# A change to a kernel

A Trainium2 kernel in Tile. Each change is traced through the code before it is run; then its result is given, and at the end why.

## The inputs

From the reference program:

~~~python
D_MODEL = 1024
BATCH = 1
SEQ = 256
DEPTH = 2
HEAD_DIM = D_MODEL // 16
A_HEADS = 4
B_HEADS = 4
C_HEADS = 8
C_KV_HEADS = 2
DIFF_DK = HEAD_DIM // 2
DIFF_DV = HEAD_DIM
CMP_LEN = 32
CMP_STRIDE = 16
CMP_HIDDEN = 2 * HEAD_DIM
SLC_BLOCK = 64
SLC_TOPN = 16
NSA_WINDOW = 512
SWA_WINDOW = 128
QBLK = 128
N_EXPERTS = 8
TOP_K = 2
D_FF_EXPERT = 7 * D_MODEL // 2
D_FF_DENSE = 2816
MOE_BLK = 256
PLE_DIM = 256
LN_EPS = 1e-5
NEG_INF = -1e30
FORCE_SCORE = 1e9
DN_ALPHA = (2 * DEPTH) ** 0.25
DN_BETA = (8 * DEPTH) ** -0.25
N_DENSE = (DEPTH + 1) // 2
N_MOE = DEPTH // 2
PROJ_SIZES = (A_HEADS * HEAD_DIM, 6 * HEAD_DIM, 3 * A_HEADS,
              B_HEADS * 2 * DIFF_DK, B_HEADS * 2 * DIFF_DK, B_HEADS * DIFF_DV,
              C_HEADS * HEAD_DIM, C_KV_HEADS * HEAD_DIM, C_KV_HEADS * HEAD_DIM)
N_PROJ = sum(PROJ_SIZES)
kernel_name = 'hybrid_nsa_diff_swa_moe_deepnorm'
_drawn_inputs = setup_inputs
def setup_inputs(seed: int = 0) -> dict:
    key = jax.random.key(seed)
    keys = iter(jax.random.split(key, 32))
    def nrm(shape, scale):
        return jax.random.normal(next(keys), shape, jnp.float32) * scale
    D = D_MODEL
    return {
        'x': nrm((BATCH, SEQ, D), 1.0),
        'p': nrm((DEPTH, BATCH, SEQ, PLE_DIM), 1.0),
        'w_in': nrm((DEPTH, D, N_PROJ), D ** -0.5),
        'cmp_pos': nrm((DEPTH, 2, CMP_LEN, HEAD_DIM), 0.1),
        'cmp_w1': nrm((DEPTH, 2, CMP_LEN * HEAD_DIM, CMP_HIDDEN), (CMP_LEN * HEAD_DIM) ** -0.5),
        'cmp_w2': nrm((DEPTH, 2, CMP_HIDDEN, HEAD_DIM), CMP_HIDDEN ** -0.5),
        'diff_lambda': nrm((DEPTH, 4, DIFF_DK), 0.1),
        'diff_subln': 1.0 + nrm((DEPTH, DIFF_DV), 0.1),
        'sinks': nrm((DEPTH, C_HEADS), 1.0),
        'w_out': nrm((DEPTH, D, D), D ** -0.5 * DN_BETA),
        'ln1_g': 1.0 + nrm((DEPTH, D), 0.1),
        'ln1_b': nrm((DEPTH, D), 0.02),
        'ffn_w_gate': nrm((N_DENSE, D, D_FF_DENSE), D ** -0.5),
        'ffn_w_up': nrm((N_DENSE, D, D_FF_DENSE), D ** -0.5),
        'ffn_w_down': nrm((N_DENSE, D_FF_DENSE, D), D_FF_DENSE ** -0.5 * DN_BETA),
        'moe_router': nrm((N_MOE, D, N_EXPERTS), D ** -0.5),
        'moe_w_gate': nrm((N_MOE, N_EXPERTS, D, D_FF_EXPERT), D ** -0.5),
        'moe_w_up': nrm((N_MOE, N_EXPERTS, D, D_FF_EXPERT), D ** -0.5),
        'moe_w_down': nrm((N_MOE, N_EXPERTS, D_FF_EXPERT, D), D_FF_EXPERT ** -0.5 * DN_BETA),
        'ln2_g': 1.0 + nrm((DEPTH, D), 0.1),
        'ln2_b': nrm((DEPTH, D), 0.02),
        'ple_gate': nrm((DEPTH, D, D), D ** -0.5),
        'ple_proj': nrm((DEPTH, PLE_DIM, D), PLE_DIM ** -0.5 * DN_BETA),
        'ln3_g': 1.0 + nrm((DEPTH, D), 0.1),
        'ln3_b': nrm((DEPTH, D), 0.02),
    }
def setup_inputs(seed=0):
    import zlib
    import numpy as np
    out = dict(_drawn_inputs(seed))
    spreads = {}
    factors = {'cmp_pos': 4.46, 'diff_lambda': 4.611}
    for name, (base, spread) in spreads.items():
        noise = np.random.default_rng([zlib.crc32(name.encode()), seed]).standard_normal(out[name].shape)
        drawn = base * np.exp(spread * noise) if base else spread * noise
        out[name] = __import__('jax').numpy.asarray(drawn.astype(out[name].dtype))
    for name, factor in factors.items():
        out[name] = (out[name] * factor).astype(out[name].dtype)
    return out
~~~

## The kernel

This version passes the check below. Parts that the changes do not touch are left out, as marked.

~~~python
import math
from contextlib import ExitStack
import concourse.bass as bass
import concourse.tile as tile
from concourse import mybir
from concourse._compat import with_exitstack
F32 = mybir.dt.float32
F32R = mybir.dt.float32r
BF16 = mybir.dt.bfloat16
I32 = mybir.dt.int32
AF = mybir.ActivationFunctionType
OP = mybir.AluOpType
AX = mybir.AxisListType
DEPTH, T, D, P = 2, 256, 1024, 128
NB = T // P
KD = D // P
HD = 64
# ... lines 18 to 22 left out
BIG = 1e30
_S = [2.0 ** (-8.0 * i / 16) for i in range(1, 17)]
SLOPES_C, SLOPES_A, SLOPES_B = _S[:8], _S[8::2], _S[9::2]
GELU = 2.0 * math.sqrt(2.0 / math.pi)
def dram(t, offset, ap):
    return bass.AP(tensor=t.tensor, offset=t.offset + offset, ap=ap)
@with_exitstack
def tile_decoder_trunk(
    ctx: ExitStack, tc: tile.TileContext,
    x, p, w_in, cmp_pos, cmp_w1, cmp_w2, diff_lambda, diff_subln, sinks, w_out, ln1_g, ln1_b,
    ffn_w_gate, ffn_w_up, ffn_w_down, moe_router, moe_w_gate, moe_w_up, moe_w_down, ln2_g, ln2_b,
    ple_gate, ple_proj, ln3_g, ln3_b, out,
):
    nc = tc.nc
    const = ctx.enter_context(tc.tile_pool(name="const", bufs=1))
    ring = ctx.enter_context(tc.tile_pool(name="ring", bufs=6))
    spl = ctx.enter_context(tc.tile_pool(name="spl", bufs=1))
    act = ctx.enter_context(tc.tile_pool(name="act", bufs=1))
    small = ctx.enter_context(tc.tile_pool(name="small", bufs=6))
    psum = ctx.enter_context(tc.tile_pool(name="psum", bufs=1, space=bass.MemoryType.PSUM))
    phase = {}
    def open_phase(name):
        st = ExitStack()
        phase["pool"] = st.enter_context(tc.tile_pool(name=name, bufs=1))
        return st
# ... lines 48 to 54 stand in the diff
        return psum.tile(shape, dt, name="a", tag="a", bufs=4)
    def raw(parts, width):
        t = ring.tile([P, 2048], F32, name="raw", tag="raw")
        for dst, src in parts:
            nc.sync.dma_start(dst(t[:, :width]), src)
        return t[:, :width]
    def split_tiles():
        return (spl.tile([P, 2048], F32R, name="hi", tag="hi", bufs=3),
                spl.tile([P, 2048], F32R, name="lo", tag="lo", bufs=2))
    def split(hi, lo, src):
        nc.scalar.copy(hi, src)
        nc.vector.tensor_sub(lo, src, hi.bitcast(F32))
    def load_split(parts, width):
        t = raw(parts, width)
        hi, lo = split_tiles()
        split(hi[:, :width], lo[:, :width], t)
        return hi, lo
    def mm3(o, lh, ll, rh, rl, start, stop):
        nc.tensor.matmul(o, lh, rh, start=start, stop=False)
        nc.tensor.matmul(o, ll, rh, start=False, stop=False)
        nc.tensor.matmul(o, lh, rl, start=False, stop=stop)
    def w2k(shape=(P, 512), dt=F32):
        return ph(shape, "w2", dt, bufs=6)
    xt = []
    for b in range(NB):
        t = x_tile()
        nc.sync.dma_start(t, x[0, b * P:(b + 1) * P, :])
        xt.append(t)
    ip = const.tile([P, P], F32, name="ip", tag="ip")
    nc.gpsimd.iota(ip, pattern=[[1, P]], base=0, channel_multiplier=-1, allow_small_or_imprecise_dtypes=True)
    ident = const.tile([P, P], F32, name="ident", tag="ident")
    nc.vector.tensor_scalar(ident, ip, 0.0, None, op0=OP.is_equal)
    identb = const.tile([P, P], BF16, name="identb", tag="identb")
    nc.vector.tensor_copy(identb, ident)
    swap = const.tile([P, P], F32, name="swap", tag="swap")
    nc.vector.tensor_copy(swap[:, :HD], ident[:, HD:])
    nc.vector.tensor_copy(swap[:, HD:], ident[:, :HD])
    before = const.tile([P, P], BF16, name="before", tag="before")
    nc.vector.tensor_scalar(before, ip, 0.0, None, op0=OP.is_gt)
# ... lines 94 to 97 left out
    NA, NBB, NCC = 0, 4, 8
    dcmp = const.tile([P, NB, N_CMP], F32, name="dcmp", tag="dcmp")
    nc.gpsimd.iota(dcmp, pattern=[[P, NB], [-16, N_CMP]], base=-31, channel_multiplier=1,
                   allow_small_or_imprecise_dtypes=True)
    mcmp = const.tile([P, NB, N_CMP], F32, name="mcmp", tag="mcmp")
    nc.vector.tensor_scalar(mcmp, dcmp, 0.0, BIG, op0=OP.is_lt, op1=OP.mult)
# ... lines 104 to 107 left out
    nc.vector.tensor_scalar(any_cmp, dcmp[:, :, 0], 0.0, None, op0=OP.is_ge)
    hblk = const.tile([P, 4], F32, name="hblk", tag="hblk")
    nc.gpsimd.iota(hblk, pattern=[[-N_CMP, 4]], base=0, channel_multiplier=1, allow_small_or_imprecise_dtypes=True)
    hblk2 = const.tile([P, 4], F32, name="hblk2", tag="hblk2")
    nc.vector.tensor_scalar(hblk2, hblk, float(N_CMP), None, op0=OP.is_lt)
    nc.vector.scalar_tensor_tensor(hblk, hblk, 0.0, hblk2, op0=OP.is_ge, op1=OP.mult)
    slot_i = const.tile([P, P], F32, name="slot_i", tag="slot_i")
    nc.gpsimd.iota(slot_i, pattern=[[1, P]], base=0, channel_multiplier=0, allow_small_or_imprecise_dtypes=True)
    tie = const.tile([P, N_EXP, N_EXP], F32, name="tie", tag="tie")
    nc.gpsimd.iota(tie, pattern=[[1, N_EXP], [-1, N_EXP]], base=0, channel_multiplier=0,
                   allow_small_or_imprecise_dtypes=True)
# ... lines 119 to 122 left out
    sk = const.tile([P, DEPTH, 8], F32, name="sk", tag="sk")
    sub = const.tile([P, DEPTH, HD], F32, name="sub", tag="sub")
    pos = const.tile([HD, P], F32, name="pos", tag="pos")
    cw2 = const.tile([P, DEPTH, 2, P], F32, name="cw2", tag="cw2")
    rout = const.tile([P, KD, N_EXP], F32, name="rout", tag="rout")
    def load_small():
        nc.sync.dma_start(dl.rearrange("p a b c d -> p (a b c d)"), dram(diff_lambda, 0, [[0, P], [1, DEPTH * 128]]))
        nc.sync.dma_start(sk.rearrange("p a b -> p (a b)"), dram(sinks, 0, [[0, P], [1, DEPTH * 8]]))
        nc.sync.dma_start(sub.rearrange("p a b -> p (a b)"), dram(diff_subln, 0, [[0, P], [1, DEPTH * HD]]))
        nc.sync.dma_start(pos, dram(cmp_pos, 0, [[P, HD], [1, P]]))
        for s in range(2):
            nc.sync.dma_start(cw2[:, :, :, s * HD:(s + 1) * HD], cmp_w2.rearrange("l j k n -> k l j n"))
        nc.sync.dma_start(rout, moe_router[0].rearrange("(k p) e -> p k e", p=P))
    nlam = const.tile([P, DEPTH], F32, name="nlam", tag="nlam")
    nsk = const.tile([P, DEPTH, 8], F32, name="nsk", tag="nsk")
    posT = const.tile([P, HD], F32, name="posT", tag="posT")
    def prep_small():
        pr = small.tile([P, DEPTH, 2, 32], F32, name="pr", tag="pr", bufs=1)
        nc.vector.tensor_mul(pr, dl[:, :, :, 0, :], dl[:, :, :, 1, :])
        sm = small.tile([P, DEPTH, 2], F32, name="sm", tag="sm", bufs=1)
        nc.vector.tensor_reduce(sm, pr, axis=AX.X, op=OP.add)
        em = small.tile([P, DEPTH, 2], F32, name="em", tag="em", bufs=1)
        nc.scalar.activation(em, sm, AF.Exp)
        nc.vector.tensor_sub(nlam, em[:, :, 1], em[:, :, 0])
        for i in range(DEPTH):
            init = 0.8 - 0.6 * math.exp(-0.3 * i)
            nc.vector.tensor_scalar(nlam[:, i:i + 1], nlam[:, i:i + 1], -init, None, op0=OP.add)
            nc.vector.tensor_scalar(sub[:, i, :], sub[:, i, :], 1.0 - init, None, op0=OP.mult)
        nc.vector.tensor_scalar(nsk, sk, -1.0, None, op0=OP.mult)
        t = mbank([P, HD])
        nc.tensor.transpose(t, pos, ident[:HD, :HD])
# ... lines 154 to 161 stand in the diff
                c = (4 * g + k) * P
                nc.tensor.transpose(t[:, k, :], src[:, c:c + P], ident)
            s = slice(4 * g, 4 * g + 4)
            if want_f:
                nc.vector.tensor_copy(xf[:, s], t)
            if hl:
                split(xh[:, s], xl[:, s], t)
        return xf, xh, xl
    def layer_norm(y, mean_sum, g, bb):
        st = small.tile([P, 6], F32, name="st", tag="st")
# ... lines 172 to 182 stand in the diff
        nc.sync.dma_start(t[:, 0, :], dram(g, i * D, [[0, P], [1, D]]))
        nc.sync.dma_start(t[:, 1, :], dram(bb, i * D, [[0, P], [1, D]]))
        return t
    def res_ln(xb, acc, lnp):
        y = x_tile()
        ms = small.tile([P, 2], F32, name="ms", tag="ms")
        for n in range(2):
            s = slice(512 * n, 512 * n + 512)
            nc.vector.scalar_tensor_tensor(y[:, s], xb[:, s], ALPHA, acc[n], op0=OP.mult, op1=OP.add,
                                           accum_out=ms[:, n:n + 1])
# ... lines 193 to 212 stand in the diff
            n = sum(c for _, c in segs)
            parts, o = [], 0
            for c0, c in segs:
# ... lines 216 to 230 stand in the diff
        QC = [at([P, 4, P], f"QC{b}") for b in range(NB)]
        KB = at([P, 2, T], "KB")
        KC = at([P, T], "KC")
        KV = at([P, T], "KV")
        V = [at([P, 512], f"V{b}") for b in range(NB)]
        gate = [at([P, 12], f"gate{b}") for b in range(NB)]
# ... lines 237 to 299 stand in the diff
            nc.vector.tensor_copy(BL[j][:, :, 15], posT[:, (2 * i + j) * 16:(2 * i + j) * 16 + 16])
            for s in range(2):
                pr = slice(s * HD, s * HD + HD)
                v = (KV if s == j else sw)[pr].rearrange("p (n l s) -> p l n s", n=16, l=8, s=2)
# ... lines 304 to 310 stand in the diff
        hs = small.tile([P, 2, 16], F32, name="hs", tag="hs", bufs=2)
        nc.vector.tensor_copy(hs, ht)
        u = small.tile([P, 2, N_CMP], F32, name="u", tag="u", bufs=2)
        for j in range(2):
            nc.vector.tensor_scalar(u[:, j, :], hs[:, j, 0:15], hs[:, j, 15:16], None, op0=OP.add)
        q = small.tile([P, 2, N_CMP], F32, name="q", tag="q", bufs=2)
        nc.vector.tensor_mul(q, u, u)
        nc.vector.tensor_scalar(q, q, 0.044715, 1.0, op0=OP.mult, op1=OP.add)
        nc.vector.tensor_mul(q, q, u)
        nc.scalar.activation(q, q, AF.Exp, scale=-GELU)
# ... lines 321 to 398 stand in the diff
            t = small.tile([P, 4, N_CMP], F32, name="tc", tag="tc", bufs=2)
            mn = small.tile([P, 4], F32, name="mn", tag="mn")
            nc.vector.tensor_add(t, s, nbcmp[:, b])
            nc.vector.tensor_reduce(mn, t, axis=AX.X, op=OP.min)
            nc.vector.tensor_sub(t, t, mn[:, :, None].to_broadcast([P, 4, N_CMP]))
            nc.scalar.activation(t, t, AF.Exp, scale=-1.0)
            ls = small.tile([P, 4], F32, name="ls", tag="ls")
            nc.vector.tensor_reduce(ls, t, axis=AX.X, op=OP.add)
            nc.vector.reciprocal(ls, ls)
            nc.vector.scalar_tensor_tensor(ls, ls, any_cmp[:, b:b + 1], gate[b][:, 0:10:3], op0=OP.mult, op1=OP.mult)
            nc.vector.tensor_mul(t, t, ls[:, :, None].to_broadcast([P, 4, N_CMP]))
            tt = mbank([60, P])
            nc.tensor.transpose(tt, t.rearrange("p a b -> p (a b)"), ident)
# ... lines 412 to 470 stand in the diff
            else:
                r0 = 512 + (g - 2) * 128
                parts = [(v(s * HD, (s + 1) * HD),
                          w_out[i, r0 + 256 * s:r0 + 256 * s + 128, :].rearrange("(k p) n -> p k n", p=HD))
                         for s in range(2)]
            hi, lo = load_split(parts, 2048)
            for b in range(NB):
                for k in range(2):
# ... lines 479 to 487 stand in the diff
            t = mbank([P, 512])
            for k in range(KD):
                hi, lo = halves[k // 4]
                s = slice(512 * (k % 4), 512 * (k % 4) + 512)
                mm3(t, xh[:, k, :], xl[:, k, :], hi[:, s], lo[:, s], k == 0, k == KD - 1)
            ps.append(t)
        return ps
    def w512(w, c0):
        return [load_split([(lambda t: t.rearrange("p (k n) -> p k n", n=512),
                             w[512 * g:512 * g + 512, c0:c0 + 512].rearrange("(k p) n -> p k n", p=P))], 2048)
                for g in range(2)]
    def h_T(h):
        n = h.shape[1] // P
        t = mbank([P, n, P])
        for k in range(n):
            nc.tensor.transpose(t[:, k, :], h[:, k * P:(k + 1) * P], ident)
        hh = ph([P, n, P], "hh", F32R, bufs=2)
        hl = ph([P, n, P], "hl", F32R, bufs=2)
        split(hh, hl, t)
        return hh, hl
    def w_rows(w, r0):
        return load_split([(lambda t: t.rearrange("p (k n) -> p k n", n=D),
                            w[r0:r0 + 256, :].rearrange("(k p) n -> p k n", p=P))], 2048)
    def down(accs, hts, w, r0, nk, first, last):
        for g in range(nk // 2):
            hi, lo = w_rows(w, r0 + 256 * g)
            for acc, (hh, hl) in zip(accs, hts):
                for k in range(2):
                    for n in range(2):
                        s = slice(D * k + 512 * n, D * k + 512 * n + 512)
                        mm3(acc[n], hh[:, 2 * g + k, :], hl[:, 2 * g + k, :], hi[:, s], lo[:, s],
                            first and g == 0 and k == 0, last and g == nk // 2 - 1 and k == 1)
    def swiglu_h(g, u, n=512):
        s = w2k((P, n))
# ... lines 522 to 524 left out
    def ffn(xt, lnp):
        wg, wu, wd = ffn_w_gate[0], ffn_w_up[0], ffn_w_down[0]
        fctx = open_phase("ffn")
        xT = [to_T(xt[b], False) for b in range(NB)]
        accs = [[abank([P, 512]) for _ in range(2)] for _ in range(NB)]
# ... lines 530 to 553 left out
    def moe(xt, lnp):
        wg, wu, wd = moe_w_gate[0], moe_w_up[0], moe_w_down[0]
# ... lines 556 to 568 left out
        for b in range(NB):
# ... lines 570 to 587 left out
            nc.vector.scalar_tensor_tensor(tmp, s1, 1.0, L[:, b], op0=OP.mult, op1=OP.mult, accum_out=lv[:, 0:1])
            nc.vector.scalar_tensor_tensor(tmp, s2, 1.0, L[:, b], op0=OP.mult, op1=OP.mult, accum_out=lv[:, 1:2])
            nc.vector.tensor_sub(lv[:, 2:3], lv[:, 1:2], lv[:, 0:1])
            nc.scalar.activation(lv[:, 2:3], lv[:, 2:3], AF.Exp)
            nc.vector.tensor_scalar(lv[:, 3:4], lv[:, 2:3], 1.0, None, op0=OP.add)
            nc.vector.reciprocal(lv[:, 3:4], lv[:, 3:4])
            nc.vector.tensor_mul(lv[:, 2:3], lv[:, 2:3], lv[:, 3:4])
            nc.vector.tensor_scalar(s2, s2, lv[:, 2:3], None, op0=OP.mult)
            nc.vector.scalar_tensor_tensor(G[:, b], s1, lv[:, 3:4], s2, op0=OP.mult, op1=OP.add)
# ... lines 597 to 603 left out
        for b in range(NB):
            t = mbank([P, N_EXP])
            for bb in range(b):
                nc.tensor.matmul(t, ones_b, selb[:, bb], start=(bb == 0), stop=False)
            nc.tensor.matmul(t, before, selb[:, b], start=(b == 0), stop=True)
            off = mt([P, N_EXP], "off", bufs=2)
            nc.vector.tensor_scalar(off, sel[:, b], -1000.0, 1000.0, op0=OP.mult, op1=OP.add)
            nc.vector.tensor_add(slot[:, b], t, off)
        t = mbank([P, N_EXP])
# ... lines 613 to 618 left out
        xp = mt([P, NB, 3, D], "xp", BF16)
        f = []
        for b in range(NB):
            rem = x_tile()
            nc.scalar.copy(xp[:, b, 0, :], xt[b])
            nc.vector.tensor_sub(rem, xt[b], xp[:, b, 0, :])
            nc.scalar.copy(xp[:, b, 1, :], rem)
            nc.vector.tensor_sub(rem, rem, xp[:, b, 1, :])
            nc.scalar.copy(xp[:, b, 2, :], rem)
            t = mt([P, D], "f", bufs=2)
            nc.vector.memset(t, 0.0)
            f.append(t)
        def gather(e):
# ... lines 632 to 639 stand in the diff
                    c = (4 * g + k) * P
                    for b in range(NB):
                        for j in range(3):
                            nc.tensor.matmul(t[:, k, :], xp[:, b, j, c:c + P], oh[:, b, :],
                                             start=(b == 0 and j == 0), stop=(b == NB - 1 and j == 2))
                split(xh[:, 4 * g:4 * g + 4], xl[:, 4 * g:4 * g + 4], t)
            t = mbank([P, 3])
            for b in range(NB):
                nc.tensor.matmul(t, oh[:, b, :], Gp[:, b, e, :], start=(b == 0), stop=(b == NB - 1))
            gs = mt([P, 1], "gs", bufs=2)
            nc.vector.tensor_reduce(gs, t, axis=AX.X, op=OP.add)
            tb = mbank([P, NB, P], BF16)
# ... lines 652 to 655 left out
            return xh, xl, gs, ohT
        for e in range(N_EXP):
            xh, xl, gs, ohT = gather(e)
            acc = [abank([P, 512]) for _ in range(2)]
            for c in range(D_EXP // 512):
                ps = gate_up([w512(wg[e], 512 * c), w512(wu[e], 512 * c)], xh, xl)
                ht = h_T(swiglu_h(*ps))
                down([acc], [ht], wd[e], 512 * c, 4, c == 0, c == D_EXP // 512 - 1)
            yh = mt([P, D], "xf", F32R, bufs=2)
            yl = mt([P, D], "xf", F32R, bufs=2)
            for n in range(2):
                s = slice(512 * n, 512 * n + 512)
                nc.scalar.activation(yh[:, s], acc[n], AF.Copy, scale=gs)
                nc.vector.scalar_tensor_tensor(yl[:, s], acc[n], gs, yh[:, s].bitcast(F32), op0=OP.mult, op1=OP.subtract)
                for b in range(NB):
                    t = abank([P, 512])
# ... lines 672 to 674 left out
        full = nc.values_load(most_i[0:1, 0:1], min_val=0, max_val=T)
        with tc.If(full > P):
            with tc.For_i(0, N_EXP, 1) as e:
                def rows(w, r0, n, c0, m):
                    k = n // P
                    return raw([(lambda t: t.rearrange("p (k n) -> p k n", n=m),
                                 w[bass.ds(e, 1), r0:r0 + n, c0:c0 + m].rearrange("o (k p) n -> p (o k) n", p=P))],
                               k * m).rearrange("p (k n) -> p k n", n=m)
                oh = w2k([P, NB, P])
                sl = small.tile([P, NB, 1], F32, name="sl", tag="sl", bufs=1)
                ge = small.tile([P, NB, 1], F32, name="ge", tag="ge", bufs=1)
                nc.vector.tensor_scalar(sl, slot[:, :, bass.ds(e, 1)], -float(P), None, op0=OP.add)
# ... lines 687 to 707 left out
                acc = [abank([P, 512]) for _ in range(2)]
# ... lines 709 to 739 left out
        res = [res_ln(xt[b], [f[b][:, 0:512], f[b][:, 512:1024]], lnp) for b in range(NB)]
        mctx.close()
        return res
    def ple_pre(i):
# ... lines 744 to 754 left out
        hi, lo = w_rows(ple_proj[i], 0)
        res = []
# ... lines 757 to 766 left out
    def ple(i, xt, pp, lnp):
        xT = [to_T(xt[b], False) for b in range(NB)]
        acc = [[abank([P, 512]) for _ in range(2)] for _ in range(NB)]
        for g in range(4):
            hi, lo = w_rows(ple_gate[i], 256 * g)
# ... lines 772 to 777 left out
        res = []
        for b in range(NB):
            es = []
# ... lines 781 to 788 left out
    for i in range(DEPTH):
        xt = mixers(i, xt)
        lnp = load_ln(ln2_g, ln2_b, i)
        xt = ffn(xt, lnp) if i % 2 == 0 else moe(xt, lnp)
        pctx = open_phase(f"ple{i}")
        pp = ple_pre(i)
        xt = ple(i, xt, pp, load_ln(ln3_g, ln3_b, i))
# ... lines 796 to 802 left out
def kernel(**inputs):
# ... lines 804 to 809 left out
    arrays, args = {}, []
    for name in _INS:
        a = _np.ascontiguousarray(inputs[name])
        arrays[f"in_{name}_dram"] = a
        args.append(nc.dram_tensor(f"in_{name}_dram", a.shape, _mybir.dt.from_np(a.dtype), kind="ExternalInput").ap())
    for i, (shape, dtype) in enumerate(_OUTS):
        dt = _mybir.dt.from_np(_np.dtype(dtype))
        args.append(nc.dram_tensor(f"out_{i}_dram", shape, dt, kind="ExternalOutput").ap())
# ... lines 818 to 822 left out
~~~

## The check

Each version is built for the chip and then run in the instruction-level simulator with its race detector on. The run must end, and the outputs must be finite and agree with the reference within bounds. A version can fail by a data race, a semaphore race, a deadlock, NaN or inf, wrong values, a read of memory that it has not written, or a refusal by the build. The simulator fills memory that was never written with NaN and refuses most reads of bytes that still belong to an earlier tile. Tile gives a tile its slot at its first write; tiles of one tag take their slots in the order in which the code first writes them, while other ready work may be reordered; a deadlock over slots is found when the kernel is built.

## Change 1, to the kernel above

~~~diff
--- before.py
+++ after.py
@@ -48,7 +48,7 @@
     def ph(shape, tag, dt=F32, bufs=1):
         return phase["pool"].tile(list(shape), dt, name=tag, tag=tag, bufs=bufs)
     def x_tile():
-        return act.tile([P, D], F32, name="x", tag="x", bufs=5)
+        return act.tile([P, D], F32, name="x", tag="x", bufs=4)
     def mbank(shape, dt=F32):
         return psum.tile(shape, dt, name="m", tag="m", bufs=4)
     def abank(shape, dt=F32):
@@ -154,8 +154,8 @@
         nc.vector.tensor_copy(posT, t)
     def to_T(src, want_f, hl=True):
         xf = ph([P, KD, P], "xf", bufs=2) if want_f else None
-        xh = act.tile([P, KD, P], F32R, name="xh", tag="xh", bufs=2) if hl else None
-        xl = act.tile([P, KD, P], F32R, name="xl", tag="xl", bufs=2) if hl else None
+        xh = act.tile([P, KD, P], F32R, name="xh", tag="xh", bufs=4) if hl else None
+        xl = act.tile([P, KD, P], F32R, name="xl", tag="xl", bufs=4) if hl else None
         for g in range(2):
             t = mbank([P, 4, P])
             for k in range(4):
@@ -172,11 +172,12 @@
         nc.vector.tensor_scalar(st[:, 0:1], mean_sum[:, 0:1], mean_sum[:, 1:2], -1.0 / D, op0=OP.add, op1=OP.mult)
         z = x_tile()
         nc.scalar.activation(z, y, AF.Square, bias=st[:, 0:1], accum_out=st[:, 1:2])
+        nc.vector.scalar_tensor_tensor(y, y, st[:, 0:1], g, op0=OP.add, op1=OP.mult)
         nc.vector.tensor_scalar(st[:, 2:3], st[:, 1:2], 1.0 / D, EPS, op0=OP.mult, op1=OP.add)
         nc.gpsimd.tensor_tensor(st[:, 3:4], st[:, 2:3], neg_half[:, 0:1], op=OP.pow)
-        nc.vector.tensor_scalar(z, y, st[:, 0:1], st[:, 3:4], op0=OP.add, op1=OP.mult)
-        nc.vector.tensor_mul(z, z, g)
-        nc.vector.tensor_add(z, z, bb)
+        for n in range(2):
+            s = slice(512 * n, 512 * n + 512)
+            nc.vector.scalar_tensor_tensor(z[:, s], y[:, s], st[:, 3:4], bb[:, s], op0=OP.mult, op1=OP.add)
         return z
     def load_ln(g, bb, i):
         t = act.tile([P, 2, D], F32, name="lnp", tag="lnp", bufs=1)
@@ -193,20 +194,7 @@
         return layer_norm(y, ms, lnp[:, 0, :], lnp[:, 1, :])
     def mixers(i, xt):
         attn = open_phase(f"attn{i}")
-        def at(shape, tag, bufs=1, dt=F32):
-            return ph(shape, tag, dt, bufs)
-        dist = w2k((P, T))
-        nc.gpsimd.iota(dist, pattern=[[-1, T]], base=P, channel_multiplier=1, allow_small_or_imprecise_dtypes=True)
-        m_causal = w2k((P, T))
-        nc.vector.tensor_scalar(m_causal, dist, 0.0, BIG, op0=OP.is_lt, op1=OP.mult)
-        m_win = w2k((P, T))
-        nc.vector.tensor_scalar(m_win, dist, float(P), BIG, op0=OP.is_ge, op1=OP.mult)
-        nc.vector.tensor_add(m_win, m_win, m_causal)
-        nbias = ph([P, 16, T], "nbias")
-        for h in range(16):
-            s, m = ((SLOPES_A[h], m_causal) if h < 4 else (SLOPES_B[h - 4], m_causal) if h < 8
-                    else (SLOPES_C[h - 8], m_win))
-            nc.vector.scalar_tensor_tensor(nbias[:, h, :], dist, s, m, op0=OP.mult, op1=OP.add)
+        at = ph
         def win(c0, n):
             return w_in[i, :, c0:c0 + n].rearrange("(k p) n -> p k n", p=P)
         def wtile(segs):
@@ -216,15 +204,28 @@
                 parts.append((lambda t, o=o, c=c, n=n: t.rearrange("p (k n) -> p k n", n=n)[:, :, o:o + c], win(c0, c)))
                 o += c
             return raw(parts, KD * n).rearrange("p (k n) -> p k n", n=n)
+        wQa = wtile([(0, 256)])
+        wKa = wtile([(384, 64), (384, 64), (512, 64), (512, 64)])
         xT = [to_T(xt[b], True) for b in range(NB)]
-        wA = wtile([(0, 256)])
-        wB = wtile([(256, 128), (384, 64), (384, 64)])
-        wC = wtile([(512, 64), (512, 64), (1932, 128)])
+        wVr = wtile([(448, 64), (576, 64), (2060, 128)])
+        wVb = wtile([(1164, 256)])
         wg = at([P, KD, 12], "wg")
         nc.sync.dma_start(wg, win(640, 12))
         if i == 0:
             load_small()
             prep_small()
+        dist = at((P, T), "t", bufs=4)
+        nc.gpsimd.iota(dist, pattern=[[-1, T]], base=P, channel_multiplier=1, allow_small_or_imprecise_dtypes=True)
+        m_causal = at((P, T), "t", bufs=4)
+        nc.vector.tensor_scalar(m_causal, dist, 0.0, BIG, op0=OP.is_lt, op1=OP.mult)
+        m_win = at((P, T), "t", bufs=4)
+        nc.vector.tensor_scalar(m_win, dist, float(P), BIG, op0=OP.is_ge, op1=OP.mult)
+        nc.vector.tensor_add(m_win, m_win, m_causal)
+        nbias = at([P, 16, T], "nbias")
+        for h in range(16):
+            s, m = ((SLOPES_A[h], m_causal) if h < 4 else (SLOPES_B[h - 4], m_causal) if h < 8
+                    else (SLOPES_C[h - 8], m_win))
+            nc.vector.scalar_tensor_tensor(nbias[:, h, :], dist, s, m, op0=OP.mult, op1=OP.add)
         KSW = at([P, 2, T], "KSW")
         QA = [at([P, 2, P], f"QA{b}") for b in range(NB)]
         QB = [at([P, 2, P], f"QB{b}") for b in range(NB)]
@@ -237,63 +238,81 @@
         def proj(b, o, lhs):
             for k in range(KD):
                 nc.tensor.matmul(o, lhs(k), xT[b][0][:, k, :], start=(k == 0), stop=(k == KD - 1))
-        for b in range(NB):
-            t = mbank([P, 4, P])
-            proj(b, t[:, 0, :], lambda k: wA[:, k, 0:128])
-            proj(b, t[:, 1, :], lambda k: wA[:, k, 128:256])
-            proj(b, t[:, 2, :], lambda k: wB[:, k, 128:256])
-            proj(b, t[:, 3, :], lambda k: wC[:, k, 0:128])
+        def softmax_unit(b, maps, scores, finish, sink=None):
+            n, W = len(maps), P * (b + 1)
+            s = mbank([P, n, W])
+            t = at((P, n, W), "t", bufs=4)
+            mn = small.tile([P, 4], F32, name="mn", tag="mn")
+            ls = small.tile([P, 4], F32, name="ls", tag="ls")
+            args = [scores(m) for m in maps]
+            for a, (lhsT, rhs, _) in enumerate(args):
+                nc.tensor.matmul(s[:, a, :], lhsT, rhs, start=True, stop=True)
+            for a, (_, _, nb) in enumerate(args):
+                nc.vector.tensor_tensor_reduce(out=t[:, a, :], in0=s[:, a, :], in1=nbias[:, nb, T - W:], scale=1.0,
+                                               scalar=3e38, op0=OP.add, op1=OP.min, accum_out=mn[:, a:a + 1])
+            if sink is not None:
+                es = small.tile([P, 4], F32, name="es", tag="es")
+                nc.vector.tensor_tensor(mn[:, :n], mn[:, :n], nsk[:, i, sink:sink + n], op=OP.min)
+                nc.vector.tensor_add(es[:, :n], mn[:, :n], sk[:, i, sink:sink + n])
+                nc.scalar.activation(es[:, :n], es[:, :n], AF.Exp)
+            for a in range(n):
+                nc.scalar.activation(t[:, a, :], t[:, a, :], AF.Exp, bias=mn[:, a:a + 1], scale=-1.0,
+                                     accum_out=ls[:, a:a + 1])
+            if sink is not None:
+                nc.vector.tensor_add(ls[:, :n], ls[:, :n], es[:, :n])
+            nc.vector.reciprocal(ls[:, :n], ls[:, :n])
+            finish(t, ls)
+            return t
+        def scaled(t, ls, a):
+            nc.vector.tensor_scalar(t[:, a, :], t[:, a, :], ls[:, a:a + 1], None, op0=OP.mult)
+        def transposed(b, t, maps):
+            o = mbank([P, len(maps), b + 1, P])
+            for g, a in enumerate(maps):
+                for kb in range(b + 1):
+                    nc.tensor.transpose(o[:, g, kb, :], t[:, a, kb * P:(kb + 1) * P], ident)
+            r = at((P, len(maps), b + 1, P), "r", bufs=4)
+            nc.scalar.copy(r, o)
+            return r
+        mix = [(act.tile([P, KD, P], F32R, name="mh", tag="xh", bufs=4), act.tile([P, KD, P], F32R, name="ml", tag="xl", bufs=4))
+               for _ in range(NB)]
+        for b in range(NB):
+            t = abank([P, 4, P])
+            for j in range(2):
+                proj(b, t[:, j, :], lambda k: wQa[:, k, j * P:(j + 1) * P])
+            for j in range(2):
+                proj(b, t[:, 2 + j, :], lambda k: wKa[:, k, j * P:(j + 1) * P])
             nc.scalar.activation(QA[b], t[:, 0:2, :], AF.Copy, scale=-HD ** -0.5)
             nc.vector.tensor_copy(KSW[:, :, b * P:(b + 1) * P], t[:, 2:4, :])
-        for b in range(NB):
-            t = mbank([P, 2, P])
-            proj(b, t[:, 0, :], lambda k: wB[:, k, 0:128])
-            nc.vector.tensor_copy(KV[:, b * P:(b + 1) * P], t[:, 0, :])
-            for k in range(KD):
-                nc.tensor.matmul(t[:, 1, 0:12], xT[b][0][:, k, :], wg[:, k, :], start=(k == 0), stop=(k == KD - 1))
-            nc.scalar.activation(gate[b], t[:, 1, 0:12], AF.Exp, scale=-1.0)
-            nc.vector.tensor_scalar(gate[b], gate[b], 1.0, None, op0=OP.add)
-            nc.vector.reciprocal(gate[b], gate[b])
-        wVb = wtile([(1164, 256)])
-        wVr = wtile([(448, 64), (576, 64), (2060, 128)])
         vs = []
         for g in range(2):
             hi, lo = split_tiles()
             h4, l4 = (t.rearrange("p (k n) -> p k n", n=512) for t in (hi, lo))
             s = slice(4 * g, 4 * g + 4)
-            for o, n, src in ((0, 128, wVr[:, s, 0:128]), (128, 256, wVb[:, s, :]), (384, 128, wVr[:, s, 128:256])):
+            for o, n, src in ((0, 128, wVr[:, s, 0:128]), (384, 128, wVr[:, s, 128:256]), (128, 256, wVb[:, s, :])):
                 split(h4[:, :, o:o + n], l4[:, :, o:o + n], src)
             vs.append((h4, l4))
-        for b in range(NB):
-            t = mbank([P, 512])
+        wKV = wtile([(256, 128), (1932, 128)])
+        w1 = [raw([(lambda t: t.rearrange("p (l n) -> p l n", n=P),
+                    cmp_w1[i, j].rearrange("(l p) n -> p l n", p=P))], 2048).rearrange("p (l n) -> p l n", n=P)
+              for j in range(2)]
+        for b in range(NB):
+            t = abank([P, 512])
             for k in range(KD):
                 h4, l4 = vs[k // 4]
                 mm3(t, xT[b][1][:, k, :], xT[b][2][:, k, :], h4[:, k % 4, :], l4[:, k % 4, :], k == 0, k == KD - 1)
             nc.scalar.copy(V[b], t)
-        wQb = wtile([(652, 256)])
-        wKb = wtile([(908, 256)])
-        for b in range(NB):
-            t = mbank([P, 4, P])
-            for j in range(2):
-                proj(b, t[:, j, :], lambda k: wQb[:, k, j * P:(j + 1) * P])
-                proj(b, t[:, 2 + j, :], lambda k: wKb[:, k, j * P:(j + 1) * P])
-            nc.scalar.activation(QB[b], t[:, 0:2, :], AF.Copy, scale=-32 ** -0.5)
-            nc.vector.tensor_copy(KB[:, :, b * P:(b + 1) * P], t[:, 2:4, :])
-        wQc = []
-        for j in range(2):
-            wQc.append(wtile([(1420 + 256 * g + 64 * r, 64) for r in (2 * j, 2 * j + 1) for g in range(2)]))
-        for b in range(NB):
-            t = mbank([P, 4, P])
-            for r in range(4):
-                proj(b, t[:, r, :], lambda k: wQc[r // 2][:, k, (r % 2) * P:(r % 2) * P + P])
-            nc.scalar.activation(QC[b], t, AF.Copy, scale=-HD ** -0.5)
-            t = mbank([P, P])
-            proj(b, t, lambda k: wC[:, k, 128:256])
-            nc.vector.tensor_copy(KC[:, b * P:(b + 1) * P], t)
-        w1 = [raw([(lambda t: t.rearrange("p (l n) -> p l n", n=P),
-                    cmp_w1[i, j].rearrange("(l p) n -> p l n", p=P))], 2048).rearrange("p (l n) -> p l n", n=P)
-              for j in range(2)]
-        sw = mbank([P, T])
+        for b in range(NB):
+            t = abank([P, 3, P])
+            proj(b, t[:, 0, :], lambda k: wKV[:, k, 0:128])
+            proj(b, t[:, 1, :], lambda k: wKV[:, k, 128:256])
+            for k in range(KD):
+                nc.tensor.matmul(t[:, 2, 0:12], xT[b][0][:, k, :], wg[:, k, :], start=(k == 0), stop=(k == KD - 1))
+            nc.vector.tensor_copy(KV[:, b * P:(b + 1) * P], t[:, 0, :])
+            nc.vector.tensor_copy(KC[:, b * P:(b + 1) * P], t[:, 1, :])
+            nc.scalar.activation(gate[b], t[:, 2, 0:12], AF.Exp, scale=-1.0)
+            nc.vector.tensor_scalar(gate[b], gate[b], 1.0, None, op0=OP.add)
+            nc.vector.reciprocal(gate[b], gate[b])
+        sw = abank([P, T])
         nc.tensor.matmul(sw, swap, KV, start=True, stop=True)
         BL = [at([P, 16, 16], f"BL{j}") for j in range(2)]
         for j in range(2):
@@ -304,7 +323,7 @@
                 for hf in range(2):
                     eng = nc.scalar.copy if s != j else nc.vector.tensor_copy
                     eng(BL[j][pr, 8 * hf:8 * hf + 8, 0:15], v[:, :, hf:hf + 15, s])
-        ht = mbank([P, 2, 16])
+        ht = abank([P, 2, 16])
         for j in range(2):
             for l in range(16):
                 nc.tensor.matmul(ht[:, j, :], w1[j][:, l, :], BL[j][:, l, :], start=(l == 0), stop=(l == 15))
@@ -321,78 +340,21 @@
         nc.vector.tensor_scalar(q, q, 1.0, None, op0=OP.add)
         nc.vector.reciprocal(q, q)
         nc.vector.tensor_mul(u, u, q)
-        t = mbank([P, 512])
+        t = abank([P, 512])
         nc.tensor.matmul(t[:, 0:N_CMP], cw2[:, i, 0, :], u[:, 0, :], start=True, stop=True)
         for s in range(2):
             nc.vector.tensor_copy(kcb[s * HD:(s + 1) * HD, s, :], t[s * HD:(s + 1) * HD, 0:N_CMP])
         u4 = small.tile([P, 4, N_CMP], F32, name="u4", tag="u4", bufs=2)
         nc.vector.tensor_copy(u4, u[:, 1, None, :].to_broadcast([P, 4, N_CMP]))
-        t = mbank([P, 512])
-        nc.tensor.matmul(t[:60, 0:HD], u4, cw2[:, i, 1, 0:HD], start=True, stop=True)
+        nc.tensor.matmul(t[:60, 256:256 + HD], u4, cw2[:, i, 1, 0:HD], start=True, stop=True)
         vcb = at([60, 4, HD], "vcb")
         for h in range(4):
-            nc.vector.tensor_scalar(vcb[:, h, :], t[:60, 0:HD], hblk[:60, h:h + 1], None, op0=OP.mult)
-        mix = []
-        def softmax_unit(b, maps, scores, factor, sink=None):
-            n, W = len(maps), P * (b + 1)
-            s = mbank([P, n, W])
-            t = w2k((P, n, W))
-            mn = small.tile([P, 4], F32, name="mn", tag="mn")
-            ls = small.tile([P, 4], F32, name="ls", tag="ls")
-            for a, m in enumerate(maps):
-                lhsT, rhs, nb = scores(m)
-                nc.tensor.matmul(s[:, a, :], lhsT, rhs, start=True, stop=True)
-                nc.vector.tensor_tensor_reduce(out=t[:, a, :], in0=s[:, a, :], in1=nbias[:, nb, T - W:], scale=1.0,
-                                               scalar=3e38, op0=OP.add, op1=OP.min, accum_out=mn[:, a:a + 1])
-            if sink is not None:
-                es = small.tile([P, 4], F32, name="es", tag="es")
-                nc.vector.tensor_tensor(mn[:, :n], mn[:, :n], nsk[:, i, sink:sink + n], op=OP.min)
-                nc.vector.tensor_add(es[:, :n], mn[:, :n], sk[:, i, sink:sink + n])
-                nc.scalar.activation(es[:, :n], es[:, :n], AF.Exp)
-            for a in range(n):
-                nc.scalar.activation(t[:, a, :], t[:, a, :], AF.Exp, bias=mn[:, a:a + 1], scale=-1.0,
-                                     accum_out=ls[:, a:a + 1])
-            if sink is not None:
-                nc.vector.tensor_add(ls[:, :n], ls[:, :n], es[:, :n])
-            nc.vector.reciprocal(ls[:, :n], ls[:, :n])
-            factor(ls)
-            dg = w2k((P, n, P))
-            for a in range(n):
-                nc.vector.tensor_scalar(dg[:, a, :], ident, ls[:, a:a + 1], None, op0=OP.mult)
-            return t, dg
-        def transposed(b, t, dg, groups):
-            n = len(groups)
-            o = mbank([P, n, b + 1, P])
-            for g, ms in enumerate(groups):
-                for kb in range(b + 1):
-                    for a in ms:
-                        nc.tensor.matmul(o[:, g, kb, :], t[:, a, kb * P:(kb + 1) * P], dg[:, a, :],
-                                         start=(a == ms[0]), stop=(a == ms[-1]))
-            r = w2k((P, n, b + 1, P))
-            nc.scalar.copy(r, o)
-            return r
+            nc.vector.tensor_scalar(vcb[:, h, :], t[:60, 256:256 + HD], hblk[:60, h:h + 1], None, op0=OP.mult)
+        wQc = [wtile([(1420 + 256 * g + 64 * r, 64) for r in (2 * j, 2 * j + 1) for g in range(2)]) for j in range(2)]
         for b in range(NB):
             W, n = P * (b + 1), 4 // (b + 1)
-            mh = act.tile([P, KD, P], F32R, name="xh", tag="xh", bufs=2)
-            ml = act.tile([P, KD, P], F32R, name="xl", tag="xl", bufs=2)
-            mix.append((mh, ml))
+            mh, ml = mix[b]
             OA = abank([P, 2, P])
-            done = []
-            for j in range(2):
-                both = [(br, 2 * j + g) for br in range(2) for g in range(2)]
-                for u0 in range(0, 4, n):
-                    maps = both[u0:u0 + n]
-                    def sc(m):
-                        br, h = m
-                        pr = slice((h % 2) * HD, (h % 2) * HD + HD)
-                        return QA[b][pr, h // 2, :], KSW[pr, br, :W], NA + h
-                    def fac(ls):
-                        for o in range(0, n, 2):
-                            br, h = maps[o]
-                            nc.vector.tensor_mul(ls[:, o:o + 2], ls[:, o:o + 2], gate[b][:, 3 * h + 1 + br:3 * h + 5 + br:3])
-                    t, dg = softmax_unit(b, maps, sc, fac)
-                    r = transposed(b, t, dg, [[a] for a in range(n)])
-                    done += [(m, r[:, a]) for a, m in enumerate(maps)]
             s = mbank([P, 4, N_CMP])
             for j in range(2):
                 nc.tensor.matmul(s[:, 2 * j:2 * j + 2, :], QA[b][:, j, :], kcb, start=True, stop=True)
@@ -412,59 +374,99 @@
             ct = small.tile([60, P], F32, name="ct", tag="ct", bufs=2)
             nc.vector.tensor_copy(ct, tt)
             for j in range(2):
-                for (br, h), r in done:
-                    if h // 2 == j:
+                both = [(br, 2 * j + g) for br in range(2) for g in range(2)]
+                for u0 in range(0, 4, n):
+                    maps = both[u0:u0 + n]
+                    def sc(m):
+                        br, h = m
+                        pr = slice((h % 2) * HD, (h % 2) * HD + HD)
+                        return QA[b][pr, h // 2, :], KSW[pr, br, :W], h
+                    def fin(t, ls):
+                        for o in range(0, n, 2):
+                            br, h = maps[o]
+                            nc.vector.tensor_mul(ls[:, o:o + 2], ls[:, o:o + 2], gate[b][:, 3 * h + 1 + br:3 * h + 5 + br:3])
+                        for a in range(n):
+                            scaled(t, ls, a)
+                    r = transposed(b, softmax_unit(b, maps, sc, fin), range(n))
+                    if u0 == 0:
+                        nc.tensor.matmul(OA[:, j, :], vcb[:, 2 * j:2 * j + 2, :].rearrange("p a b -> p (a b)"), ct,
+                                         start=True, stop=False)
+                    for a, (br, h) in enumerate(maps):
                         for kb in range(b + 1):
                             nc.tensor.matmul(OA[(h % 2) * HD:(h % 2) * HD + HD, j, :], V[kb][:, br * HD:br * HD + HD],
-                                             r[:, kb, :], start=(br == 0 and kb == 0), stop=False)
-                nc.tensor.matmul(OA[:, j, :], vcb[:, 2 * j:2 * j + 2, :].rearrange("p a b -> p (a b)"), ct,
-                                 start=False, stop=True)
+                                             r[:, a, kb, :], start=False, stop=(br == 1 and kb == b))
             split(mh[:, 0:2, :], ml[:, 0:2, :], OA)
-            OB = abank([P, 4, HD])
+        for b in range(NB):
+            t = abank([P, 4, P])
+            for r in range(4):
+                proj(b, t[:, r, :], lambda k: wQc[r // 2][:, k, (r % 2) * P:(r % 2) * P + P])
+            nc.scalar.activation(QC[b], t, AF.Copy, scale=-HD ** -0.5)
+        wQb = wtile([(652, 256)])
+        wKb = wtile([(908, 256)])
+        for b in range(NB):
+            W, n = P * (b + 1), 4 // (b + 1)
+            mh, ml = mix[b]
+            OC = abank([P, 4, P])
+            for g in range(2):
+                for r0 in range(0, 4, n):
+                    def sc(r):
+                        pr = slice(g * HD, g * HD + HD)
+                        return QC[b][pr, r, :], KC[pr, :W], 8 + 4 * g + r
+                    def fin(t, ls):
+                        for a in range(n):
+                            scaled(t, ls, a)
+                    r_ = transposed(b, softmax_unit(b, list(range(r0, r0 + n)), sc, fin, sink=4 * g + r0), range(n))
+                    for a in range(n):
+                        for kb in range(b + 1):
+                            nc.tensor.matmul(OC[g * HD:(g + 1) * HD, r0 + a, :],
+                                             V[kb][:, 384 + HD * g:448 + HD * g], r_[:, a, kb, :],
+                                             start=(kb == 0), stop=(kb == b))
+            split(mh[:, 4:8, :], ml[:, 4:8, :], OC)
+        for b in range(NB):
+            t = abank([P, 4, P])
+            for j in range(2):
+                proj(b, t[:, j, :], lambda k: wQb[:, k, j * P:(j + 1) * P])
+            for j in range(2):
+                proj(b, t[:, 2 + j, :], lambda k: wKb[:, k, j * P:(j + 1) * P])
+            nc.scalar.activation(QB[b], t[:, 0:2, :], AF.Copy, scale=-32 ** -0.5)
+            nc.vector.tensor_copy(KB[:, :, b * P:(b + 1) * P], t[:, 2:4, :])
+        lnp = load_ln(ln1_g, ln1_b, i)
+        for b in range(NB):
+            W, n = P * (b + 1), 4 // (b + 1)
+            mh, ml = mix[b]
+            OB = mbank([P, 4, HD])
             for m0 in range(0, 8, n):
-                maps = list(range(m0, m0 + n))
                 def sc(m):
                     o = (m % 4) * 32
-                    return QB[b][o:o + 32, m // 4, :], KB[o:o + 32, m // 4, :W], NBB + m // 2
-                def fac(ls):
+                    return QB[b][o:o + 32, m // 4, :], KB[o:o + 32, m // 4, :W], 4 + m // 2
+                def fin(t, ls):
                     nc.vector.tensor_scalar(ls[:, 1:n:2], ls[:, 1:n:2], nlam[:, i:i + 1], None, op0=OP.mult)
-                t, dg = softmax_unit(b, maps, sc, fac)
-                r = transposed(b, t, dg, [[a, a + 1] for a in range(0, n, 2)])
+                    for a in range(0, n, 2):
+                        scaled(t, ls, a)
+                        nc.vector.scalar_tensor_tensor(t[:, a, :], t[:, a + 1, :], ls[:, a + 1:a + 2], t[:, a, :],
+                                                       op0=OP.mult, op1=OP.add)
+                r = transposed(b, softmax_unit(b, list(range(m0, m0 + n)), sc, fin), range(0, n, 2))
                 for a in range(n // 2):
                     h = m0 // 2 + a
                     for kb in range(b + 1):
                         nc.tensor.matmul(OB[:, h, :], r[:, a, kb, :], V[kb][:, 128 + HD * h:192 + HD * h],
                                          start=(kb == 0), stop=(kb == b))
-            sq = w2k((P, 4, HD))
+            sq = at((P, 4, HD), "t", bufs=4)
             nc.scalar.activation(sq, OB, AF.Square)
             rs = small.tile([P, 4], F32, name="rs", tag="rs", bufs=2)
             nc.vector.tensor_reduce(rs, sq, axis=AX.X, op=OP.add)
             nc.vector.tensor_scalar(rs, rs, 1.0 / HD, EPS, op0=OP.mult, op1=OP.add)
             nc.gpsimd.tensor_tensor(rs, rs, neg_half, op=OP.pow)
-            ob = w2k((P, 4, HD))
+            ob = at((P, 4, HD), "t", bufs=4)
             nc.vector.tensor_mul(ob, OB, rs[:, :, None].to_broadcast([P, 4, HD]))
             nc.vector.tensor_mul(ob, ob, sub[:, i, None, :].to_broadcast([P, 4, HD]))
             t = mbank([P, 2, P])
             for j in range(2):
                 nc.tensor.transpose(t[:, j, :], ob[:, 2 * j:2 * j + 2, :].rearrange("p a b -> p (a b)"), ident)
             split(mh[:, 2:4, :], ml[:, 2:4, :], t)
-            OC = abank([P, 4, P])
-            for g in range(2):
-                for r0 in range(0, 4, n):
-                    def sc(r):
-                        pr = slice(g * HD, g * HD + HD)
-                        return QC[b][pr, r, :], KC[pr, :W], NCC + 4 * g + r
-                    t, dg = softmax_unit(b, list(range(r0, r0 + n)), sc, lambda ls: None, sink=4 * g + r0)
-                    r_ = transposed(b, t, dg, [[a] for a in range(n)])
-                    for a in range(n):
-                        for kb in range(b + 1):
-                            nc.tensor.matmul(OC[g * HD:(g + 1) * HD, r0 + a, :],
-                                             V[kb][:, 384 + HD * g:448 + HD * g], r_[:, a, kb, :],
-                                             start=(kb == 0), stop=(kb == b))
-            split(mh[:, 4:8, :], ml[:, 4:8, :], OC)
-        lnp = load_ln(ln1_g, ln1_b, i)
         acc = [[abank([P, 512]) for _ in range(2)] for _ in range(NB)]
-        for g in range(4):
+        order = (0, 2, 3, 1)
+        for g in order:
             v = (lambda lo_, hi_: (lambda t: t.rearrange("p (k n) -> p k n", n=D)[lo_:hi_]))
             if g < 2:
                 parts = [(v(0, P), w_out[i, 256 * g:256 * g + 256, :].rearrange("(k p) n -> p k n", p=P))]
@@ -479,9 +481,11 @@
                     c = 2 * g + k
                     for n in range(2):
                         s = slice(D * k + 512 * n, D * k + 512 * n + 512)
-                        mm3(acc[b][n], mix[b][0][:, c, :], mix[b][1][:, c, :], hi[:, s], lo[:, s], c == 0, c == KD - 1)
+                        mm3(acc[b][n], mix[b][0][:, c, :], mix[b][1][:, c, :], hi[:, s], lo[:, s],
+                            g == order[0] and k == 0, g == order[-1] and k == 1)
+        res = [res_ln(xt[b], acc[b], lnp) for b in range(NB)]
         attn.close()
-        return [res_ln(xt[b], acc[b], lnp) for b in range(NB)]
+        return res
     def gate_up(parts, xh, xl):
         ps = []
         for halves in parts:
@@ -632,8 +636,8 @@
             oh = mt([P, NB, P], "oh", BF16, bufs=2)
             for b in range(NB):
                 nc.vector.tensor_scalar(oh[:, b, :], slot_i, slot[:, b, e:e + 1], None, op0=OP.is_equal)
-            xh = act.tile([P, KD, P], F32R, name="xh", tag="xh", bufs=2)
-            xl = act.tile([P, KD, P], F32R, name="xl", tag="xl", bufs=2)
+            xh = act.tile([P, KD, P], F32R, name="xh", tag="xh", bufs=4)
+            xl = act.tile([P, KD, P], F32R, name="xl", tag="xl", bufs=4)
             for g in range(2):
                 t = mbank([P, 4, P])
                 for k in range(4):
~~~

### Trace

1. Hunks in order.
 - `x_tile`: tag "x" goes 5 to 4 slots of 4096 bytes per partition.
 - `to_T`: tags "xh" and "xl" go from 2 to 4 slots each, 4096 bytes a slot.
 - `layer_norm`: y is rewritten in place, z written in halves.
 - `mixers` head: the mask tiles move from tag "w2" to "t" (4 slots); `wA`, `wB`, `wC` become `wQa`, `wKa`, `wKV` in the ring of 6.
 - `softmax_unit` and `transposed`: probabilities are scaled in place and transposed; tiles "t" and "r", 4 slots each.
 - Projections move to `abank`; the second compression matmul goes to columns 256:320 of the same bank.
 - OA accumulation is opened by the `vcb` matmul; the order is now A, C, B; OB moves to `mbank`.
 - w_out runs in order (0, 2, 3, 1); `attn.close()` comes after `res_ln`.
 - `gather`: "xh" and "xl" bufs 4.

2. Slots of "x". xt0 and xt1 are live, then y0 and z0 make four. `res_ln` for b=1 needs y1: xt0 had its last read in y0, and y0 had its last read in z0, so two slots come free without waiting on y1. z1 takes the other. In `moe`, rem for b=0 ends before rem for b=1 needs its slot. The `ple` and `ple_pre` bodies are left out, so their x tiles cannot be counted.

3. `layer_norm`. Does the in-place write damage the Square? `nc.scalar.activation(z, y, AF.Square, ...)` precedes it and Tile orders the write after that read. Then z = ((y - mean)*g)*rstd + b, which equals the old result. st[:, 0:1] still holds the negative mean. Closed.

4. Weight columns. `wKa` holds 384 twice and 512 twice, the old KSW blocks. `wKV` holds 256:384 and 1932:2060, the old KV and KC. `wVr` is unchanged. The split writes 0:128, 384:512 and 128:384, all 512 columns.
 Ring: wQa, wKa, wVr, wVb, wKV, w1[0] fill six slots; w1[1] needs one of them to come free, for instance wQa's, whose last reader is the QA projection, already written above it in the code and needing only xT. wQc needs two more, for instance wKa's and wVr's, both read before. No cycle.

5. Slots of "xh". xT takes 2 and `mix` takes 2, four in all. In the next phase xT for `ffn` takes the slots that the V projection has left. No cycle.

6. Softmax tiles. Tag "t" holds dist, m_causal and m_win, then the first unit's t; the second unit takes the slot of one of these three once the nbias loop has read it for the last time. Shapes: b=0 has n=4, W=128, so 512 columns; b=1 has n=2, W=256, again 512, one bank. For B, t[a]*ls[a] + t[a+1]*ls[a+1] with the odd ls multiplied by `nlam` matches the old pair sum over two diagonals. Its destination is also in1 at the same addresses, so each element is read before it is replaced. Sinks enter ls before the reciprocal. Closed.

7. OA bits. For j=0 the `vcb` matmul has start=True over 128 partitions, then head matmuls add with start=False. For j=1 start=True clears the bank's bits, as the Trainium skill's PSUM page states, but only bits, and j=0 is complete by then. For b=1 the start comes only at u0=0 and u0=2 adds to it. The w_out flags are (g=0, k=0) and (g=1, k=1), first and last trips. The compression bank: the second start=True clears bits, not kcb's data, and each group is one matmul. Closed.

8. PSUM slots. `mbank` has 4 and `abank` 4, eight banks. OB holds one m slot while s and o rotate through three. The acc of w_out takes 4 a slots after OA and OC have been split. Closed.

9. SBUF space while the attn pool is open, in bytes per partition.
 - ring 6*8192 = 49152; spl 5*8192 = 40960.
 - act: x 16384, xh 16384, xl 16384, lnp 8192 = 57344.
 - Sum 147456.
 - attn: xf 8192, wg 384, t 8192, r 8192, nbias 16384, KSW 2048, QA 2048, QB 2048, QC 4096, KB 2048, KC 1024, KV 1024, V 4096, gate about 128, BL 2048, vcb 1024. Together 62976.
 - Sum 210432.
 - const, printed tiles: ip 512, ident 512, identb 256, swap 512, before 256, slot_i 512, tie 256, sub 512, pos 512, cw2 2048, rout 256, posT 256 = 6400. dl is read as [P, 2, 2, 2, 32] F32, 1024 more: 7424.
 - Sum 217856, before "small" (ct 1024, tc, u4, pr, st, mn and others, about 4 KB).
 The limit: the Trainium skill's SBUF page gives 224 KiB active less 16 KiB descriptor scratch, about 208 KiB, 212992 bytes. The printed tiles alone exceed it by 4864 bytes, and with small by about 9 KB.

10. Does the same count admit the passing code? Old differences: xh and xl less 16384, x plus 4096, t and r less 16384, w2 plus 12288, net less 16384. That gives 201472 plus small, about 206 KB, below 212992. So the count agrees with the passing version and puts the new one over. No tile counted is phantom: `lnp` is in `act`, and all the attn tags stay in one pool until `attn.close()`. Padding only adds. The constructor of nc is left out; if it shrank the scratch, the limit would rise to at most 229376 and the kernel could fit.

11. Weighing. The arithmetic, flags, column ranges and ring order all close. The remaining fault is the SBUF total: 16384 bytes of net growth on a phase with far less room. It would be met when pools are placed, before any simulation. The forecast is a refusal by the build for lack of space. The doubt lies in the omitted constructor and in the exact usable size.

Verdict before the run: the build refuses it (chance of passing: 24 in 100).

### Result

The version was refused by the build.

~~~text
ValueError: Not enough space for pool "attn0" with 61.5 kb per partition, max_allocated=0 in MemoryType.SB. There was 50.8125 kb per partition left
  Pool allocated at kernel.py:46
  line 823, in kernel: tile_decoder_trunk(tc, *args)
~~~

## Trying a fix

Steps 9 to 11 found this fault. Pool "attn0" asks for 61.5 kb, which is the 62976 bytes of step 9, and 50.8125 kb is left: 10.6875 kb short. Returning "xh" and "xl" to two slots frees 16 kb; the V projection is the last reader of the hi and lo `xT`, before `mix` is written.

~~~diff
--- before.py
+++ after.py
@@ -155,6 +155,6 @@
     def to_T(src, want_f, hl=True):
         xf = ph([P, KD, P], "xf", bufs=2) if want_f else None
-        xh = act.tile([P, KD, P], F32R, name="xh", tag="xh", bufs=4) if hl else None
-        xl = act.tile([P, KD, P], F32R, name="xl", tag="xl", bufs=4) if hl else None
+        xh = act.tile([P, KD, P], F32R, name="xh", tag="xh", bufs=2) if hl else None
+        xl = act.tile([P, KD, P], F32R, name="xl", tag="xl", bufs=2) if hl else None
         for g in range(2):
             t = mbank([P, 4, P])
@@ -274,5 +274,5 @@
             nc.scalar.copy(r, o)
             return r
-        mix = [(act.tile([P, KD, P], F32R, name="mh", tag="xh", bufs=4), act.tile([P, KD, P], F32R, name="ml", tag="xl", bufs=4))
+        mix = [(act.tile([P, KD, P], F32R, name="mh", tag="xh", bufs=2), act.tile([P, KD, P], F32R, name="ml", tag="xl", bufs=2))
                for _ in range(NB)]
         for b in range(NB):
@@ -637,6 +637,6 @@
             for b in range(NB):
                 nc.vector.tensor_scalar(oh[:, b, :], slot_i, slot[:, b, e:e + 1], None, op0=OP.is_equal)
-            xh = act.tile([P, KD, P], F32R, name="xh", tag="xh", bufs=4)
-            xl = act.tile([P, KD, P], F32R, name="xl", tag="xl", bufs=4)
+            xh = act.tile([P, KD, P], F32R, name="xh", tag="xh", bufs=2)
+            xl = act.tile([P, KD, P], F32R, name="xl", tag="xl", bufs=2)
             for g in range(2):
                 t = mbank([P, 4, P])
~~~

The room for "attn0" becomes 66.8125 kb against 61.5 kb, and `act` ends 4 kb smaller than in the passing kernel, so the later phases should fit too. `mix` first takes slots at the A splits, after the V projection has read both hi and lo `xT` tiles, so no slot cycle arises. The risk left is the four slots of "x": the bodies of `ple_pre` and `ple` are left out and may need a fifth. That is the main doubt. Chance of passing: 75 in 100.

The patched version failed with a data race.

~~~text
PsumBankConflict: PSUM bank conflict (core 0): PE WRITE(m_550) and the earlier PE WRITE(m_550) both use PSUM bank 1, partitions 0-31, and nothing orders them: the earlier instruction is PE instruction #216 and engine PE is only synchronized with PE instructions through #214. PSUM collision: two Tensor Engine matmuls from different row tiles (stationary operands at SBUF partitions 0 and 64, tiling mode 64x128) write the same PSUM bank quadrant (partitions 0-127 and 0-127) without ordering. The PE array runs different row tiles of one tiling mode concurrently; on trn2 this is NRT error 1004 (PSUM_COLLISION) at 4 or more fp32 columns per matmul and silently wrong sums at 1-2 columns. Order the two with a semaphore wait, or put them on different banks. (neuron-cc's scheduler fences such pairs, in a pass concourse does not run; Tile serializes the accesses to each PSUM bank.)
[cut]
~~~

### A second try, on top of the first

The first fault is gone: the build now places "attn0", and the run shows a fault that the refusal hid. Two TensorE writes to m_550, in bank 1, come from row tiles at SBUF partitions 0 and 64, with no order between them. In `softmax_unit` the first loop over `args` issues every score matmul into one bank before any `tensor_tensor_reduce`. For A, `pr` alternates between partitions 0 and 64; for B, `o` takes 0, 32, 64 and 96. Tile leaves two TensorE accesses to queue order, which does not separate row tiles. Before the change a VectorE reduction of that bank stood between neighbouring matmuls, and its waits ordered them. A repair can restore that order; one loop serves A and B alike, and C, whose `g` fixes one row tile, comes to no harm.

~~~diff
--- before.py
+++ after.py
@@ -246,7 +246,6 @@
             ls = small.tile([P, 4], F32, name="ls", tag="ls")
             args = [scores(m) for m in maps]
-            for a, (lhsT, rhs, _) in enumerate(args):
+            for a, (lhsT, rhs, nb) in enumerate(args):
                 nc.tensor.matmul(s[:, a, :], lhsT, rhs, start=True, stop=True)
-            for a, (_, _, nb) in enumerate(args):
                 nc.vector.tensor_tensor_reduce(out=t[:, a, :], in0=s[:, a, :], in1=nbias[:, nb, T - W:], scale=1.0,
                                                scalar=3e38, op0=OP.add, op1=OP.min, accum_out=mn[:, a:a + 1])
~~~

Each score matmul after the first now waits for the reduction of the previous map, which waited for that map's matmul, so no two row tiles write the bank unordered. No tile or slot count changes, and the build already accepted the rest. The other printed matmuls that share a bank start their operands at partition 0. The remaining risk is a later fault, in values or bank order, that the early stop at instruction #216 hid. Chance of passing: 85 in 100.

The patched version passed the check.

The run confirms that the space and the bank order suffice together; the patched version was not run on a chip. The patch cures both faults. It gives up the extra "xh" and "xl" slots and the back-to-back score matmuls, which C, with one row tile per unit, could have kept. The second forecast's "early stop at instruction #216" is false: the message names #216 as the earlier of the two writes, and the run stopped at a later one.

## Why change 1 failed

Two rules decide. Pools that are open together share each partition, and a phase pool is placed whole: this comes from the first message. Before the change, two slots for each split half left enough room.

The second fault is a matter of row tiles. The Trainium skill's PSUM page says that different row tiles may not write one PSUM bank at the same time, and that software has to order them. Before the change, the VectorE reduction between two score matmuls supplied that order.

On a chip. The build refuses this version, so no program exists and nothing reaches a chip.

The trace in hindsight. Step 9 decided the refusal, with its attn sum of 62976 bytes. Its "const, printed tiles" sum of 6400 is false: it omits `dcmp`, `mcmp`, `hblk`, `hblk2`, `sk`, `nsk` and `nlam`, whose first two alone are 120 bytes each. The totals built on it, 217856 and the excess of 4864, are too small for the same reason, as is the 201472 of step 10. Its "by about 9 KB" is also false: the shortfall is 10944 bytes. The "about 4 KB" for "small" was a guess, as some of its lines are left out. The result settles step 10's doubt: the left-out constructor did not make room.

Step 6 ends in "Closed" after checking the shapes and values of the softmax tiles, but it never asks which SBUF partitions the score operands start at, or what stands between two matmuls of one bank. Step 11's "The remaining fault is the SBUF total" is false as well: the first try's run met the race once the pool fitted. Step 2 could not count the x tiles of `ple` and `ple_pre`; the patched version passed with four slots of "x".

To carry over. When a change raises `bufs` in a pool that stays open, add up the open pools and the phase pool in bytes and compare the total with the about 208 KiB that the SBUF page gives. When a change takes away work that stood between two matmuls, for instance by splitting a loop of matmul and reduction into two, check whether they write one PSUM bank from different row tiles with nothing left to order them.
